# A change to a kernel

A Trainium2 kernel in raw Bass. Each change is traced through the code before it is run; then its result is given, and at the end why.

## The inputs

From the reference program:

~~~python
D_MODEL = 1024
BATCH = 1
SEQ = 1024
DEPTH = 2
GRID_W = 64
CTX_LEN = 256
EPS = 1e-6
Q_BLOCK = 128
ROPE_THETA = 10000.0
F32 = jnp.float32
POOL_WINDOWS = (2, 4, 8, 16)
POOL_GROUP = D_MODEL // 8
POOL_WIDTH = POOL_GROUP * len(POOL_WINDOWS)
DIFF_HEADS = 4
DIFF_HEAD_DIM = 64
DIFF_V_DIM = 2 * DIFF_HEAD_DIM
DIFF_QK_WIDTH = DIFF_HEADS * 2 * DIFF_HEAD_DIM
DIFF_WIDTH = DIFF_HEADS * DIFF_V_DIM
AB_IN_WIDTH = POOL_WIDTH + 2 * DIFF_QK_WIDTH + DIFF_WIDTH
AB_OUT_WIDTH = POOL_WIDTH + DIFF_WIDTH
MLA_HEADS = 16
MLA_NOPE = 64
MLA_ROPE = 32
MLA_QK = MLA_NOPE + MLA_ROPE
MLA_V = 64
MLA_Q_RANK = 384
MLA_KV_RANK = 256
FFN_HIDDEN = -(-(8 * D_MODEL) // (3 * 256)) * 256
N_AB = (DEPTH + 1) // 2
N_MLA = DEPTH // 2
kernel_name = "hybrid_pool_diffattn_mla_prefix_dit"
~~~

The reference program's inputs, by name, type and shape:

~~~text
x: float32 [1, 1024, 1024]
c: float32 [1, 1024]
ctx: float32 [1, 256, 1024]
c_ctx: float32 [1024]
mod_w: float32 [2, 1024, 6144]
mod_b: float32 [2, 6144]
norm_mix_g: float32 [2, 1024]
norm_ffn_g: float32 [2, 1024]
ffn_w_gate: float32 [2, 1024, 2816]
ffn_w_up: float32 [2, 1024, 2816]
ffn_w_down: float32 [2, 2816, 1024]
ab_w_in: float32 [1, 1024, 2048]
ab_w_out: float32 [1, 1024, 1024]
pool_w: float32 [1, 4, 128, 128]
pool_scale: float32 [1, 512]
diff_q_norm_g: float32 [1, 64]
diff_k_norm_g: float32 [1, 64]
diff_lam_q1: float32 [1, 64]
diff_lam_k1: float32 [1, 64]
diff_lam_q2: float32 [1, 64]
diff_lam_k2: float32 [1, 64]
diff_subln_g: float32 [1, 128]
mla_w_dq: float32 [1, 1024, 384]
mla_q_lat_g: float32 [1, 384]
mla_w_uq: float32 [1, 384, 1536]
mla_w_dkv: float32 [1, 1024, 288]
mla_kv_lat_g: float32 [1, 256]
mla_w_ukv: float32 [1, 256, 2048]
mla_q_norm_g: float32 [1, 96]
mla_k_norm_g: float32 [1, 96]
mla_w_out: float32 [1, 1024, 1024]
~~~

## The kernel

This version passes the check below. Parts that the changes do not touch are left out, as marked.

~~~python
from contextlib import ExitStack
import numpy as np
import concourse.bass as bass
from concourse import mybir
F32 = mybir.dt.float32
F32R = mybir.dt.float32r
ALU = mybir.AluOpType
ACT = mybir.ActivationFunctionType
AX = mybir.AxisListType
D = 1024
KT = D // 128
LAT, CTX = 1024, 256
T = LAT + CTX
# ... lines 14 to 18 left out
HEADS1, NOPE, ROPE, VD1 = 16, 64, 32, 64
QK1 = NOPE + ROPE
Q_RANK, KV_RANK = 384, 256
# ... lines 22 to 26 left out
BANK = 512
CHUNKS = ((0, 512), (512, 512), (1024, 256))
RANGES = ((0, LAT, 0), (LAT, T, 1))
TT = T // 128
QT = LAT // 128
VEC = {}
def _vec_columns():
    at = 0
# ... lines 35 to 57 left out
class Env:
# ... lines 59 to 61 left out
    def sbuf(self, ctx):
        return lambda name, shape, dt: ctx.enter_context(self.nc.sbuf_tensor(name, shape, dt))
# ... lines 64 to 67 left out
        def sem(name):
            self.live.append(self.nc.alloc_semaphore(name=name))
            return self.live[-1]
# ... lines 71 to 100 left out
    at = 0
# ... lines 102 to 109 left out
def attention0(e, qs, ks, vs, P, p1, pt, o_sb, sq, tmp, ahi, alo, pooled, mixp, w_out):
    nc, S = e.nc, e.scratch
    N, PT, RING_P = 10 * HEADS0, 6, 6
# ... lines 113 to 115 left out
        sb, sem = e.phase(ctx)
# ... lines 117 to 123 left out
        M0, CB, M1, TB, OB = 0, 2 * BANK, 2 * BANK + 2 * CTX, 5 * BANK, 7 * BANK
# ... lines 125 to 168 left out
                def values(h):
                    if h >= 2:
                        sp.wait_ge(s["pv"], 21 * (h - 1))
                    sp.dma_start(vs[:, h % 2, :, :].rearrange("p t v -> p (t v)"), S["v0"][h, :, :]).then_inc(s[f"v{h % 2}"], 16)
# ... lines 173 to 229 left out
                def turn(u):
                    J, k = pair_of(u)
                    if k == 0:
                        pe.wait_ge(s["comb"], 2 * J + 2)
                    bank_free(("u", u))
                    for x, key in enumerate(PAIRS0[J % 5][k]):
                        for y in range(2):
                            at = tbank(("u", u)) + x * 256 + y * 128
                            last = nc.tensor.transpose(e.ps[:, at:at + 128], P[:, (2 * J + y) % RING_P, key * 128:(key + 1) * 128],
                                                       e.ident[:])
                    last.then_inc(s["turn"], 1)
# ... lines 241 to 380 left out
                    nc.vector.tensor_tensor(sq[:, h % 2, 256 * p:256 * p + 256], o, o, ALU.mult).then_inc(s["sq"], 1)
# ... lines 382 to 454 left out
    for at, a, n in POOL_SEGS:
        sp.dma_start(u[:, g, at:at + n], e.scratch["u0"][g, :, a:a + n]).then_inc(e.pool_in[g], 16)
def pool_mixer(e, ahi, alo, residual, x_dram, pooled, parts, weights):
# ... lines 458 to 461 left out
    with ExitStack() as ctx:
        sb, sem = e.phase(ctx)
# ... lines 464 to 468 left out
        with nc.Block() as block:
# ... lines 470 to 481 left out
            def _(dve):
# ... lines 483 to 491 left out
                for g, w in enumerate(WINDOWS):
# ... lines 493 to 499 left out
                    while m < w:
                        dst = parts[2 * (g % 2) + m.bit_length() % 2]
# ... lines 502 to 551 left out
def heads1(e, cqh, cql, ckh, ckl, krt, ssb, spare):
    nc, S = e.nc, e.scratch
    KQ, KK = Q_RANK // 128, KV_RANK // 128
    NQ = HEADS1 * QK1
    OUTS = 8
# ... lines 557 to 560 left out
        at, taken = taken, taken + n
        ap = spare[:, at:at + n]
        return ap if len(shape) == 1 else ap.rearrange("p (a b) -> p a b", b=shape[1])
    sq, ra, rb = view(NQ), view(HEADS1, ROPE), view(HEADS1, ROPE)
# ... lines 565 to 568 left out
    at = (TT + 1) * ROPE
    krot = e.squares[:, at:at + TT * ROPE].rearrange("p (t f) -> p t f", f=ROPE)
    with ExitStack() as ctx:
        sb, sem = e.phase(ctx)
        kn, wqh = sb("h1_kn", [128, 4, NQ], F32), sb("h1_wqh", [128, 3, KQ, BANK], F32R)
        wkh, wkl = sb("h1_wkh", [128, 4, KK, BANK], F32R), sb("h1_wkl", [128, 4, KK, BANK], F32R)
# ... lines 575 to 577 left out
        at = e.ahead_at + 16 * NQ
# ... lines 579 to 589 left out
        stored = [sem(f"h1_stored{x}") for x in range(OUTS)]
        vstored = [sem(f"h1_vstored{x}") for x in range(2)]
        QB, KB, VBANK, TB = 0, 3 * BANK, (5 * BANK, 2 * BANK), 6 * BANK
        WORDER = (("q", 0), ("k", 0), ("q", 1), ("k", 1), ("q", 2), ("k", 2), ("k", 3))
        def raw(x):
            kind, n = WORDER[x]
            rows = KQ if kind == "q" else KK
            return qn[:, x % 4, 0:rows * BANK].rearrange("p (k f) -> p k f", f=BANK)
        def weight(x, low):
            kind, n = WORDER[x]
            return ((wqh, wql), (wkh, wkl))[kind == "k"][low][:, n, :, :]
        def split_at(kind, n):
            return WORDER.index((kind, n)) + 1
        TURNS = 8 * 9
# ... lines 604 to 616 stand in the diff
            @block.sync
            def _(sp):
# ... lines 619 to 628 left out
                def store_turn(t, u):
# ... lines 630 to 656 stand in the diff
                nc.gpsimd.tensor_scalar(gr[:, 0, :], gr[:, 0, :], QK1 ** -0.5, 1.0, ALU.mult, ALU.mult).then_inc(s["tab"], 1)
                pool.wait_ge(s["tab"], 1)
                for x, (dst, n) in enumerate(((tq, QT), (tk, TT))):
                    nc.gpsimd.tensor_tensor(dst, tk[:, 0:n, :], gr[:, x:x + 1, :].broadcast_to([128, n, 2 * ROPE]),
# ... lines 661 to 695 left out
            def _(pe):
                def project(out, t, ch, cl, wh, wl, n, kt):
                    a = slice(t * 128, (t + 1) * 128)
                    return products(nc, out, [(ch[:, k, a], cl[:, k, a], wh[:, n, k, :], wl[:, n, k, :]) for k in range(kt)])
                def query(t, n):
                    if t == 0:
                        pe.wait_ge(s["wlo"], split_at("q", n))
                    elif n == 0:
                        pe.wait_ge(s["qs"], 2 * t)
                    if t and n == 2:
                        pe.wait_ge(s["vlo"], 2 * t)
                    project(e.ps[:, QB + n * BANK:QB + (n + 1) * BANK], t, cqh, cql, wqh, wql, n, KQ).then_inc(s["unitq"], 1)
# ... lines 708 to 716 stand in the diff
                    if n == 0 and t:
                        pe.wait_ge(s["vlo"], 2 * t - 1)
                    if n == 1:
                        pe.wait_ge(s["qs"], 2 * min(t + 1, QT))
                        if t >= QT:
                            pe.wait_ge(s["vlo"], 2 * t)
                    project(e.ps[:, VBANK[n]:VBANK[n] + BANK], t, ckh, ckl, wkh, wkl, 2 + n, KK).then_inc(s["unitv"], 1)
                def turn(t, u):
# ... lines 725 to 727 left out
                    which, g = turn_source(n)
# ... lines 729 to 734 left out
                    if n >= WIDE:
                        pe.wait_ge(s["qs"], 2 * QT)
                    bank = turn_bank(n)
                    for x in range(2):
                        for y in range(2):
                            at = bank + x * 256 + y * 128
                            hd = 2 * (n % 8) + x
# ... lines 742 to 763 stand in the diff
                    act.wait_ge(e.pre_w[x] if x < 2 else wfull[x], 16)
                    nc.scalar.activation(weight(x, 0), raw(x), ACT.Copy).then_inc(s["whi"], 1)
                def out(t, u):
                    n = turn_number(t, u)
                    if n is None or n % 2:
                        return
                    which, g = turn_source(n)
                    act.wait_ge(s["turn"], n + 1)
                    if n >= OUTS:
# ... lines 773 to 778 stand in the diff
                        act.wait_ge(s["ssk"], t)
                    nc.scalar.activation(sq[:, 0:NQ], e.ps[:, QB:QB + NQ], ACT.Square).then_inc(s["sqq"], 1)
                def square_k(t):
                    act.wait_ge(s["unitk"], 2 * t + 2)
                    if t < QT:
# ... lines 784 to 790 stand in the diff
                        act.wait_ge(s["rq"], t)
                    nc.scalar.activation(sdq, ssq, ACT.Sqrt, bias=epsq[:, t:t + 1], scale=1.0 / QK1).then_inc(s["sdq"], 1)
                def root_k(t):
                    act.wait_ge(s["ssk"], t + 1)
                    if t:
                        act.wait_ge(s["rk"], t)
                    nc.scalar.activation(sdk, ssk, ACT.Sqrt, bias=epsk[:, t:t + 1], scale=1.0 / QK1).then_inc(s["sdk"], 1)
                def value_high(t, n):
                    act.wait_ge(s["unitv"], 2 * t + n + 1)
                    if t:
                        act.wait_ge(vstored[n], 32 * t)
                    nc.scalar.activation(vh[:, n, :], e.ps[:, VBANK[n]:VBANK[n] + BANK], ACT.Copy, scale=rc[:, t:t + 1]).then_inc(s["vhi"], 1)
                for x in range(7):
                    split(x)
# ... lines 805 to 812 stand in the diff
                    if t < QT:
                        square_q(t)
                    out(t, 3)
# ... lines 816 to 829 stand in the diff
                    dve.wait_ge(s["whi"], x + 1)
                    nc.vector.tensor_tensor(weight(x, 1), raw(x), weight(x, 0).bitcast(F32), ALU.subtract).then_inc(s["wlo"], 1)
                def out(t, u):
                    n = turn_number(t, u)
                    if n is None or n % 2 == 0:
                        return
                    which, g = turn_source(n)
                    dve.wait_ge(s["turn"], n + 1)
                    if n >= OUTS:
                        dve.wait_ge(stored[n % OUTS], 16 * (n // OUTS))
                    nc.vector.tensor_scalar(turned(n), e.ps[0:QK1, turn_bank(n):turn_bank(n) + BANK],
                                            (qg, kg)[which == "k"][:, 0:1], None, ALU.mult).then_inc(s["out1"], 1)
# ... lines 842 to 849 left out
                def sum_k(t):
                    dve.wait_ge(s["sqk"], t + 1)
                    if t:
                        dve.wait_ge(s["sdk"], t)
                    nc.vector.tensor_reduce(ssk, sq[:, 0:2 * BANK].rearrange("p (h d) -> p h d", d=NOPE), AX.X, ALU.add)\
                      .then_inc(s["ssk"], 1)
                def scale_q(t, half):
# ... lines 857 to 865 left out
                    nc.vector.tensor_tensor(qn[:, t % 4, cols].rearrange("p (h d) -> p h d", d=QK1),
                                            e.ps[:, QB + cols.start:QB + cols.stop].rearrange("p (h d) -> p h d", d=QK1),
                                            rq[:, 8 * half:8 * half + 8].rearrange("p (h o) -> p h o", o=1)
                                            .broadcast_to([128, HEADS1 // 2, QK1]), ALU.mult).then_inc(s["qs"], 1)
                def scale_k(t):
                    dve.wait_ge(s["sdk"], t + 1)
                    if t >= 2:
                        dve.wait_ge(s["kr"], t - 1)
                        dve.wait_ge(s["ks"], t - 1)
                    nc.vector.reciprocal(rk[:, t % 2, :], sdk).then_inc(s["rk"], 1)
                    dve.wait_ge(s["rk"], t + 1)
                    nc.vector.tensor_scalar(rkr[:, t % 2, :], rk[:, t % 2, :], sw[:, t:t + 1], None, ALU.mult).then_inc(s["rkr"], 1)
# ... lines 878 to 884 stand in the diff
                    dve.wait_ge(s["vhi"], 2 * t + n + 1)
                    nc.vector.scalar_tensor_tensor(vl[:, n, :], e.ps[:, VBANK[n]:VBANK[n] + BANK], rc[:, t:t + 1], vh[:, n, :].bitcast(F32),
                                                   ALU.mult, ALU.subtract).then_inc(s["vlo"], 1)
# ... lines 888 to 890 left out
                nc.vector.tensor_scalar(wc, ssb[:, 0:TT], 1.0 / KV_RANK, EPS, ALU.mult, ALU.add).then_inc(s["pre"], 1)
                nc.vector.tensor_scalar(epsq, ssb[:, 16:16 + QT], 1.0 / Q_RANK, EPS, ALU.mult, ALU.add).then_inc(s["pre"], 1)
# ... lines 893 to 897 left out
                nc.vector.tensor_reduce(ssr, krb_sq(krt, sq), AX.X, ALU.add).then_inc(s["pre"], 1)
# ... lines 899 to 903 left out
                for x in range(7):
# ... lines 905 to 913 stand in the diff
                    if t < QT:
                        sum_q(t, 0)
                    out(t, 3)
                    if t < QT:
                        sum_q(t, 1)
                        scale_q(t, 0)
# ... lines 920 to 940 stand in the diff
        raw, rec, whole = sb("a1_raw", [128, LAT], F32), sb("a1_recip", [64, LAT], F32), sb("a1_whole", [128, LAT], F32)
# ... lines 942 to 957 stand in the diff
            def head(h, par, tiles, more=True):
                for kk in range(KS):
                    step(h, par, tiles, kk, more)
# ... lines 961 to 965 left out
        with nc.Block() as block:
            @block.sync
# ... lines 968 to 979 stand in the diff
                        sp.dma_start(vs[:, par, :, at:at + VD1].bitcast(F32),
                                     S["v1"][x, :, :, bass.ds(h * VD1, VD1)].rearrange("t p v -> p t v"))\
                          .then_inc(s[f"v{par}"], 16)
                def reciprocals(g):
# ... lines 984 to 986 left out
                    sp.dma_start(S["sum"].rearrange("o (p x) -> (o p) x", p=128), cols[:, :]).then_inc(s["row"], 16)
# ... lines 988 to 1001 stand in the diff
                for N in range(RING):
# ... lines 1003 to 1006 left out
            def _(pe):
                def aux(g, par, u, first=False):
                    bank = XB + (u % 2) * BANK
# ... lines 1010 to 1020 stand in the diff
                            pe.wait_ge(s["unit"], 1)
                    if not first:
                        pe.wait_ge(s["auxr"], g * AUX + u + 1)
                    elif u >= 4:
                        pe.wait_ge(s["auxr"], u - 1)
# ... lines 1026 to 1051 left out
                def value(h, par, kk, x):
# ... lines 1053 to 1065 left out
                def step(h, par, tiles, kk, more):
                    units = list(UNITS.get(kk, ())) if more else []
                    for x in range(2):
                        if kk < KS - 1:
                            scores(h, par, kk + 1, x)
                        elif more:
                            scores(h + 1, 1 - par, 0, x)
                        for u in units[x:x + 1]:
                            aux(h + 1, 1 - par, u)
                    value(h, par, kk, 0)
# ... lines 1076 to 1081 stand in the diff
                for x in range(2):
                    scores(0, 0, 0, x)
                walk(pe, step)
            def place(buf, par, tile):
                return buf[64 * par:64 * par + 64, bass.ds(tile, 1), 0:LAT].rearrange("p o t -> p (o t)")
            @block.vector
            def _(dve):
                def read_aux(g, par, u, first=False):
# ... lines 1090 to 1097 left out
                    if u < 16:
                        nc.vector.tensor_reduce(top[:, q:q + 1, c], e.ps[:, bank:bank + BANK], AX.X, ALU.max).then_inc(s["auxr"], 1)
                    else:
                        nc.vector.tensor_reduce(top[:, q:q + 2, c], e.ps[:, bank:bank + BANK].rearrange("p (q k) -> p q k", k=CTX),
                                                AX.X, ALU.max).then_inc(s["auxr"], 1)
                    if u == MAXES - 1:
# ... lines 1104 to 1131 stand in the diff
                    nc.vector.reciprocal(cols[:, :], sums[:, :]).then_inc(s["cols"], 1)
                def recip_last(g, x):
                    if x == 0:
                        dve.wait_ge(s["raw"], g + 2)
                        dve.wait_ge(s["whole"], g + 1)
# ... lines 1137 to 1145 left out
                nc.vector.tensor_copy(ident[:], e.ident[:]).then_inc(s["unit"], 1)
# ... lines 1147 to 1156 left out
            def _(act):
                def step(h, par, tiles, kk, more):
                    k = h * KS + kk
                    for x in range(2):
                        act.wait_ge(s["st"], k * 2 + x + 1)
                        if x == 0:
                            act.wait_ge(s["pv"], k + 1)
                        c = slice(x * BANK, (x + 1) * BANK)
# ... lines 1165 to 1190 stand in the diff
                    nc.scalar.activation(raw[:, :], e.ps[:, OB:OB + LAT], ACT.Copy).then_inc(s["raw"], 1)
# ... lines 1192 to 1202 stand in the diff
            @block.gpsimd
            def _(pool):
                def step(h, par, tiles, kk, more):
                    k = h * KS + kk
                    for x in range(2):
                        pool.wait_ge(s["exp"], k * 4 + 2 * x + 2 + 8)
# ... lines 1209 to 1214 stand in the diff
                for par in range(2):
                    for dst, one in ((ks[QK1:QK1 + 1, par, 0, :], 1.0), (ks[QK1:QK1 + 1, par, 1, :], 0.0), (qs[QK1:QK1 + 1, par, 1, :], 0.0)):
                        nc.gpsimd.tensor_scalar(dst, zeros[:, 0:dst.shape[1]], one, 1.0, ALU.add, ALU.mult).then_inc(s["rows"], 1)
                    pool.wait_ge(s["rows"], 4 * par + 3)
# ... lines 1219 to 1227 stand in the diff
                    split_block(e, pool, mixp, 0, N, 1024)
def krb_sq(krt, sq):
    return sq[:, 0:TT * ROPE].rearrange("p (t f) -> p t f", f=ROPE)
def partial(nc, out, pairs, k0, k1):
# ... lines 1232 to 1237 left out
def mixer_ffn(e, name, stream, h, hi, lo, n_tok, w_out, w_ffn, layer, hidden, latents=None, out=None, mixp=None, split=0):
# ... lines 1239 to 1242 left out
    which = 2 * layer + 1
# ... lines 1244 to 1247 left out
    first = Piece(stream, slots(16, 4), 1)
# ... lines 1249 to 1254 left out
    UNITS = n * KT
    ST = 7 * BANK
    KV, KR, Q0 = 2, 2, 3
    with ExitStack() as ctx:
        sb, sem = e.phase(ctx)
# ... lines 1260 to 1264 left out
        if latents:
            sq, tmp = sb(f"{name}_sq", [128, 2, BANK], F32), sb(f"{name}_tmp", [128, 3, BANK], F32)
# ... lines 1267 to 1269 left out
            raw_row, whole = [vraw[:, 0, :]], vraw[:, 0, 0:BANK]
        else:
            at = -(-nc.sbuf_base // 32) * 32
            whole = sb(f"{name}_whole", [128, KT // 2, 6, BANK], F32)
# ... lines 1274 to 1276 left out
            sq, junk = whole[:, 2, 4:6, :], whole[:, 3, 4:6, :].rearrange(flat)
# ... lines 1278 to 1293 left out
        if latents:
            e.ahead = nc.alloc_sbuf_tensor_at("h1_qn", [128, 4, NQ1], F32, offset=e.ahead_at)
            t = {x: sem(f"{name}_t_{x}") for x in ("sq", "acc", "sum", "rms", "rstd", "bc", "tmp", "nhi", "nwhole", "lo0", "lo1",
                                                   "chunk", "lsq", "hi", "lo", "kr", "add", "lsum", "turn", "krt", "ss", "spill")}
            cqh, cql, ckh, ckl, krt, ssb = latents
# ... lines 1299 to 1304 left out
            TB = 6 * BANK
        else:
            stored = sem(f"{name}_stored")
# ... lines 1308 to 1366 left out
                def load(p, i, j, at):
                    load_block(e, sp, p, i, j, w_ffn[bass.ds(at, 1), :, :].rearrange("o p f -> p (o f)"))
# ... lines 1369 to 1462 left out
                    nc.gpsimd.tensor_tensor(wl[:, slot(pos), :], of, wh[:, slot(pos), :].bitcast(F32), ALU.subtract).then_inc(s["half"], 1)
# ... lines 1464 to 1705 left out
                def turn(c):
                    a, w = CHUNKS[c]
                    pe.wait_ge(t["kr"], c + 1)
                    if c:
                        pe.wait_ge(t["krt"], c)
                    for y in range(w // 128):
                        last = nc.tensor.transpose(e.ps[:, TB + y * 128:TB + (y + 1) * 128],
                                                   part[:, a + y * 128:a + (y + 1) * 128], e.ident[:])
                    last.then_inc(t["turn"], 1)
# ... lines 1715 to 1924 left out
                def recip(d, x):
                    y = part_tiles(x)
                    dve.wait_ge(d["rms"], x + 1)
                    nc.vector.reciprocal(rstd[:, y[0]:y[-1] + 1], rms[:, y[0]:y[-1] + 1]).then_inc(d["rstd"], 1)
# ... lines 1929 to 2162 left out
                def turned(c):
                    a, w = CHUNKS[c]
                    dve.wait_ge(t["turn"], c + 1)
                    src = e.ps[:, TB:TB + w].rearrange("p (t f) -> p t f", f=128)
                    nc.vector.tensor_copy(krt[:, a // 128:(a + w) // 128, :], src[:, :, 0:ROPE]).then_inc(t["krt"], 1)
# ... lines 2168 to 2204 left out
        e.nc.vector.scalar_tensor_tensor(junk, rows, 1.0, cond[c], ALU.mult, ALU.mult, accum_out=out[:, c:c + 1]).then_inc(done, 1)
def front(e, hi, lo, x, qs, ks):
    nc, S = e.nc, e.scratch
    V, K, Q, U = V0, K0, Q0_, U0
    PEMODS, FIRST, MODS, LATER, RAW = 8, 8, 16, 24, 2
    H = HEADS0
    with ExitStack() as ctx:
        sb, sem = e.phase(ctx)
# ... lines 2213 to 2220 left out
        whole = tmp[:, 3, :]
        at = -(-nc.sbuf_base // 32) * 32
        sq = sb("f_sq", [128, 2, 768], F32)
# ... lines 2224 to 2226 left out
        FOUTS = 5
# ... lines 2228 to 2245 left out
        stored = [sem(f"f_stored{y}") for y in range(FOUTS)]
# ... lines 2247 to 2249 left out
        UNITS = 3 * KT
# ... lines 2251 to 2288 left out
                def store_v(t):
                    slot = ordinal["v", t] % FOUTS
                    sp.wait_ge(s["vcopy"], t + 1)
                    dst = S["v0"].rearrange("h p (t v) -> t p h v", v=VD0)
                    for y in range(2):
                        sp.dma_start(dst[t, :, 2 * y:2 * y + 2, :], oh[:, slot, y * 256:y * 256 + 256].rearrange("p (h v) -> p h v", h=2)
                                     .bitcast(F32)).then_inc(stored[slot], 16)
                def store_turn(n):
                    j, u, slot = n % 10 // 2, n % 2, ordinal["t", n] % FOUTS
                    dst = S["k0" if n < 10 else "q0"]
                    sp.wait_ge(s["lo"], n + 1)
                    for y, buf in enumerate((oh, ol)):
                        sp.dma_start(dst[2 * u:2 * u + 2, y, :, 256 * j:256 * j + 256].rearrange("h p t -> p h t"),
                                     buf[:, slot, :].rearrange("p (h t) -> p h t", h=2).bitcast(F32))\
                          .then_inc(stored[slot], 16)
# ... lines 2304 to 2560 left out
                def value_high(t):
                    o = ordinal["v", t]
                    act.wait_ge(s["proj"], place[V, t] + 1)
                    if o >= FOUTS:
                        act.wait_ge(stored[o % FOUTS], 32 * (o // FOUTS))
                    nc.scalar.activation(oh[:, o % FOUTS, :].bitcast(F32), e.ps[:, bank(V, t):bank(V, t) + BANK], ACT.Copy).then_inc(s["vcopy"], 1)
# ... lines 2567 to 2674 left out
                def recip(c):
                    y = part_tiles(c)
                    dve.wait_ge(s["rms"], c + 1)
                    nc.vector.reciprocal(rstd[:, y[0]:y[-1] + 1], rms[:, y[0]:y[-1] + 1]).then_inc(s["rstd"], 1)
# ... lines 2679 to 2804 left out
def _walk0():
# ... lines 2806 to 2810 left out
    turns, outs, rows = {}, [], {}
# ... lines 2812 to 2837 left out
def program(nc, dram, out):
# ... lines 2839 to 2841 left out
    with top:
        sb = e.sbuf(top)
        def sem(name):
            return top.enter_context(nc.semaphore(name))
        e.scratch = {n: nc.dram_tensor("scratch_" + n, shape, dt, kind="Internal").ap() for n, shape, dt in (
# ... lines 2847 to 2850 left out
        e.ps = top.enter_context(nc.psum_tensor("ps", [128, 8 * BANK], F32))
# ... lines 2852 to 2854 left out
        e.mod = sb("mod", [128, DEPTH * 48, 2], F32)
# ... lines 2856 to 2861 stand in the diff
        e.raw_full = [sem(f"raw_full{i}") for i in range(4)]
        e.split_hi, e.split_done, e.w_used = sem("split_hi"), sem("split_done"), sem("w_used")
        def rings(ctx, slots=4, width=1024, split=True):
            new = e.sbuf(ctx)
            e.ahead_at = -(-nc.sbuf_base // 32) * 32 + 4 * AHEAD
# ... lines 2867 to 2883 left out
        ks = [at_left(f"a0_k{x}", 139264 - 30720 * x, [128, 2, 2, T], F32R) for x in range(2)]
        qs = [at_left(f"a0_q{x}", 159744 - 30720 * x, [128, 2, T], F32R) for x in range(2)]
        with ExitStack() as c:
# ... lines 2887 to 2889 left out
            lo = nc.alloc_sbuf_tensor_at("mix0_lo", [128, KT, T], F32R, offset=at)
            front(e, hi, lo, x, qs[0], ks[0])
        late = ExitStack()
        h = late.enter_context(nc.sbuf_tensor("residual0", [128, KT, T], F32, side="right"))
        at, size = nc.sbuf_top, 4 * LAT * Q_RANK // 128
# ... lines 2895 to 2900 stand in the diff
                hi, lo = acts(c2, "mixed0")
                P, p1 = at_left("a0_p", 0, [128, 6, T], F32), at_left("a0_p1", 30720, [128, T], F32)
                sq, vs = at_left("a0_sq", 194560, [128, 2, T], F32), at_left("a0_v", 61440, [128, 2, TT, VD0], F32)
                pt = at_left("a0_pt", 169984, [128, 6, BANK], F32)
                o_sb, tmp = at_left("a0_o", 182272, [128, 2, T], F32), at_left("a0_tmp", 192512, [128, 2, 256], F32)
                gated_at, ring_at = 102400, 102400 + 8 * T
# ... lines 2907 to 2925 left out
                ckh, ckl = hid[:, 0:2, :], hid[:, 2:4, :]
# ... lines 2927 to 2934 left out
        with ExitStack() as c:
            hi, lo = acts(c, "o1", LAT)
            ring_at = -(-nc.sbuf_base // 32) * 32
# ... lines 2938 to 3011 left out
    for name, key in (("mod_b", "mod_b"), ("mix_g", "norm_mix_g"), ("ffn_g", "norm_ffn_g"), ("pool_scale", "pool_scale"),
                      ("subln_g", "diff_subln_g"), ("qlat_g", "mla_q_lat_g"), ("kvlat_g", "mla_kv_lat_g")):
        put(name, _feature_major(A[key]))
    for name, key in (("q_g0", "diff_q_norm_g"), ("k_g0", "diff_k_norm_g")):
        put(name, np.tile(A[key][0], 2)[:, None])
    for name, key in (("q_g1", "mla_q_norm_g"), ("k_g1", "mla_k_norm_g")):
# ... lines 3018 to 3042 left out
~~~

## The check

Each version is built for the chip and then run in the instruction-level simulator with its race detector on. The run must end, and the outputs must be finite and agree with the reference within bounds. A version can fail by a data race, a semaphore race, a deadlock, NaN or inf, wrong values, a read of memory that it has not written, or a refusal by the build. The simulator fills memory that was never written with NaN and refuses most reads of bytes that still belong to an earlier tile.

## Change 1, to the kernel above

~~~diff
--- before.py
+++ after.py
@@ -604,13 +604,24 @@
         def turn_number(t, u):
             n = 8 * t + u - 20
             return n if 0 <= n < TURNS else None
+        def by_act(n):
+            return n >= TURNS - 16 and n % 2 == 0
         def turn_source(n):
             return ("k" if n >= 64 or n // 8 % 2 else "q"), n // 16
-        WIDE = 8 * QT - 20
+        WIDE, LAST = 8 * QT - 20, TURNS - 8
         def turned(n):
             return (even, odd)[n % 2][:, n // 2 % (OUTS // 2), :]
         def turn_bank(n):
-            return TB + n % 2 * BANK if n < WIDE else (TB, TB + BANK, QB, QB + BANK)[(n - WIDE) % 4]
+            if WIDE <= n < WIDE + 8 or n >= LAST:
+                return (TB, TB + BANK, QB, QB + BANK)[(n - WIDE) % 4]
+            return TB + n % 2 * BANK
+        def store(n):
+            which, g = turn_source(n)
+            u8 = n % 8
+            to = S[which + "1"][2 * u8:2 * u8 + 2, :, 256 * g:256 * g + 256].rearrange("h d t -> d h t")
+            return to, turned(n).rearrange("p (h t) -> p h t", h=2)
+        def key_bank(t):
+            return QB if t == TT - 1 else KB
         def turn_before(n):
             return max((m for m in range(n) if turn_bank(m) == turn_bank(n)), default=None)
         with nc.Block() as block:
@@ -630,27 +641,33 @@
                     n = turn_number(t, u)
                     if n is None:
                         return
-                    which, g = turn_source(n)
-                    dst = S[which + "1"]
+                    if by_act(n):
+                        return
                     sp.wait_ge(s[f"out{n % 2}"], n // 2 + 1)
-                    u8 = n % 8
-                    to = dst[2 * u8:2 * u8 + 2, :, 256 * g:256 * g + 256].rearrange("h d t -> d h t")
-                    sp.dma_start(to, turned(n).rearrange("p (h t) -> p h t", h=2)).then_inc(stored[n % OUTS], 16)
+                    sp.dma_start(*store(n)).then_inc(stored[n % OUTS], 16)
                 def store_v(t, half):
                     n = 2 * t + half
                     sp.wait_ge(s["vlo"], n + 1)
                     for x, buf in enumerate((vh, vl)):
                         sp.dma_start(S["v1"][x, t, :, half * BANK:(half + 1) * BANK], buf[:, n % 2, :].bitcast(F32))\
                           .then_inc(vstored[n % 2], 16)
-                for t in range(TT + 2):
+                def first_head():
+                    sp.wait_ge(stored[0], 16 * (TURNS // OUTS))
+                    sp.wait_ge(s["unitq"], 3 * QT)
+                    load_stage(e, sp, 0)
+                for t in range(TT - 1):
                     for u in range(8):
                         store_turn(t, u)
-                        if t < TT and u in (4, 6):
+                        if u in (4, 6):
                             store_v(t, u // 6)
-                for x in range(OUTS):
-                    sp.wait_ge(stored[x], 16 * (TURNS // OUTS))
-                for x in range(2):
-                    sp.wait_ge(vstored[x], 32 * TT)
+                for half in range(2):
+                    store_v(TT - 1, half)
+                for t in range(TT - 1, TT + 2):
+                    for u in range(8):
+                        store_turn(t, u)
+                        if turn_number(t, u) == LAST + 5:
+                            first_head()
+                e.stored, e.vstored = [(x, 16 * (TURNS // OUTS)) for x in stored], [(x, 32 * TT) for x in vstored]
             @block.gpsimd
             def _(pool):
                 pool.wait_ge(s["cons"], 32)
@@ -708,9 +725,13 @@
                 def key(t, n):
                     if t == 0:
                         pe.wait_ge(s["wlo"], split_at("k", n))
+                    elif n == 0 and t < TT - 1:
+                        pe.wait_ge(s["ks"], t)
                     elif n == 0:
-                        pe.wait_ge(s["ks"], t)
-                    project(e.ps[:, KB + n * BANK:KB + (n + 1) * BANK], t, ckh, ckl, wkh, wkl, n, KK).then_inc(s["unitk"], 1)
+                        pe.wait_ge(s["out0"], WIDE // 2 + 4)
+                        pe.wait_ge(s["out1"], WIDE // 2 + 4)
+                    at = key_bank(t) + n * BANK
+                    project(e.ps[:, at:at + BANK], t, ckh, ckl, wkh, wkl, n, KK).then_inc(s["unitk"], 1)
                 def value(t, n):
                     if t == 0:
                         pe.wait_ge(s["wlo"], split_at("k", 2 + n))
@@ -742,22 +763,26 @@
                             last = nc.tensor.transpose(e.ps[0:QK1, at:at + 128],
                                                        src[:, (2 * g + y) % 4, hd * QK1:(hd + 1) * QK1], e.ident[:])
                     last.then_inc(s["turn"], 1)
-                for t in range(TT + 2):
+                for t in range(TT - 1):
                     for n in range(3):
                         if t < QT:
                             query(t, n)
                         turn(t, n)
                     for n in range(2):
-                        if t < TT:
-                            key(t, n)
+                        key(t, n)
                         turn(t, 3 + n)
-                    if t < TT:
-                        value(t, 0)
+                    value(t, 0)
                     turn(t, 5)
                     turn(t, 6)
-                    if t < TT:
-                        value(t, 1)
+                    value(t, 1)
                     turn(t, 7)
+                for n in range(2):
+                    key(TT - 1, n)
+                for n in range(2):
+                    value(TT - 1, n)
+                for t in range(TT - 1, TT + 2):
+                    for u in range(8):
+                        turn(t, u)
             @block.scalar
             def _(act):
                 def split(x):
@@ -773,6 +798,9 @@
                         act.wait_ge(stored[n % OUTS], 16 * (n // OUTS))
                     nc.scalar.activation(turned(n), e.ps[0:QK1, turn_bank(n):turn_bank(n) + BANK],
                                          ACT.Copy, scale=(qg, kg)[which == "k"][:, 0:1]).then_inc(s["out0"], 1)
+                    if by_act(n):
+                        act.wait_ge(s["out0"], n // 2 + 1)
+                        act.dma_start(*store(n)).then_inc(stored[n % OUTS], 16)
                 def square_q(t):
                     act.wait_ge(s["unitq"], 3 * t + 3)
                     if t:
@@ -784,7 +812,8 @@
                         act.wait_ge(s["ssq"], 2 * t + 2)
                     else:
                         act.wait_ge(s["ssk"], t)
-                    nc.scalar.activation(sq[:, 0:2 * BANK], e.ps[:, KB:KB + 2 * BANK], ACT.Square).then_inc(s["sqk"], 1)
+                    at = key_bank(t)
+                    nc.scalar.activation(sq[:, 0:2 * BANK], e.ps[:, at:at + 2 * BANK], ACT.Square).then_inc(s["sqk"], 1)
                 def root_q(t):
                     act.wait_ge(s["ssq"], 2 * t + 2)
                     if t:
@@ -805,8 +834,8 @@
                 act.wait_ge(s["pre"], 5)
                 nc.scalar.activation(sw, wc, ACT.Sqrt).then_inc(s["sw"], 1)
                 act.wait_ge(s["rc"], 1)
-                for t in range(TT + 2):
-                    if 1 <= t <= TT:
+                for t in range(TT - 1):
+                    if t:
                         root_k(t - 1)
                     for u in range(3):
                         out(t, u)
@@ -816,14 +845,24 @@
                     if t < QT:
                         root_q(t)
                     out(t, 4)
-                    if t < TT:
-                        square_k(t)
-                        value_high(t, 0)
+                    square_k(t)
+                    value_high(t, 0)
                     out(t, 5)
                     out(t, 6)
-                    if t < TT:
-                        value_high(t, 1)
+                    value_high(t, 1)
                     out(t, 7)
+                root_k(TT - 2)
+                square_k(TT - 1)
+                for n in range(2):
+                    value_high(TT - 1, n)
+                for u in range(2):
+                    out(TT - 1, u)
+                root_k(TT - 1)
+                for u in range(2, 8):
+                    out(TT - 1, u)
+                for t in (TT, TT + 1):
+                    for u in range(8):
+                        out(t, u)
             @block.vector
             def _(dve):
                 def split(x):
@@ -878,7 +917,7 @@
                     if t >= 4:
                         dve.wait_ge(s["turn"], 16 * (t // 2) - 16)
                     nc.vector.tensor_tensor(kn[:, t % 4, :].rearrange("p (h d) -> p h d", d=QK1)[:, :, 0:NOPE],
-                                            e.ps[:, KB:KB + 2 * BANK].rearrange("p (h d) -> p h d", d=NOPE),
+                                            e.ps[:, key_bank(t):key_bank(t) + 2 * BANK].rearrange("p (h d) -> p h d", d=NOPE),
                                             rk[:, t % 2, :].rearrange("p (h o) -> p h o", o=1).broadcast_to([128, HEADS1, NOPE]),
                                             ALU.mult).then_inc(s["ks"], 1)
                 def value_low(t, n):
@@ -905,9 +944,9 @@
                     split(x)
                 dve.wait_ge(s["sw"], 1)
                 nc.vector.reciprocal(rc, sw).then_inc(s["rc"], 1)
-                for t in range(TT + 2):
+                for t in range(TT - 1):
                     out(t, 0)
-                    if 1 <= t <= TT:
+                    if t:
                         scale_k(t - 1)
                     out(t, 1)
                     out(t, 2)
@@ -920,21 +959,33 @@
                     out(t, 4)
                     if t < QT:
                         scale_q(t, 1)
-                    if t < TT:
-                        value_low(t, 0)
+                    value_low(t, 0)
                     out(t, 5)
-                    if t < TT:
-                        sum_k(t)
+                    sum_k(t)
                     out(t, 6)
-                    if t < TT:
-                        value_low(t, 1)
+                    value_low(t, 1)
                     out(t, 7)
+                scale_k(TT - 2)
+                sum_k(TT - 1)
+                for n in range(2):
+                    value_low(TT - 1, n)
+                for u in range(4):
+                    out(TT - 1, u)
+                scale_k(TT - 1)
+                for u in range(4, 8):
+                    out(TT - 1, u)
+                for t in (TT, TT + 1):
+                    for u in range(8):
+                        out(t, u)
+def load_stage(e, sp, h):
+    for name, at, n, done in (("k1", 0, T, e.stage_k), ("q1", T, LAT, e.stage_q)):
+        sp.dma_start(e.stage[0:QK1, at:at + n], e.scratch[name][bass.ds(h, 1), :, :].rearrange("o p t -> p (o t)")).then_inc(done, 16)
 def attention1(e, oh, ol, residual, mixp, w_out, ring_at):
     nc, S = e.nc, e.scratch
     with ExitStack() as ctx:
         sb, sem = e.phase(ctx)
-        qs = nc.alloc_sbuf_tensor_at("a1_q", [128, 2, 2, LAT], F32R, offset=ring_at)
-        ks = nc.alloc_sbuf_tensor_at("a1_k", [128, 2, 2, T], F32R, offset=ring_at + 16 * LAT)
+        ks = nc.alloc_sbuf_tensor_at("a1_k", [128, 2, 2, T], F32R, offset=ring_at)
+        qs = nc.alloc_sbuf_tensor_at("a1_q", [128, 2, 2, LAT], F32R, offset=ring_at + 16 * T)
         vs = sb("a1_v", [128, 2, TT, 3 * VD1], F32R)
         p = sb("a1_p", [128, 2, LAT], F32)
         ph, pl = sb("a1_ph", [128, 2, LAT], F32R), sb("a1_pl", [128, 2, LAT], F32R)
@@ -942,16 +993,18 @@
         top, neg = sb("a1_top", [128, QT, 3], F32), sb("a1_negmax", [128, QT], F32R)
         ident = sb("a1_ident", [128, 128], F32R)
         sums, cols = sb("a1_sums", [128, LAT // 128], F32), sb("a1_cols", [128, LAT // 128], F32)
-        s = {x: sem("a1_" + x) for x in ("unit", "zero", "k0", "k1", "q0", "q1", "qkhi", "qklo", "v0", "v1", "rows", "aux", "auxr", "neg", "st", "exp", "pl",
+        assert nc.sbuf_base <= e.stage_at
+        s = {x: sem("a1_" + x) for x in ("begun", "unit", "zero", "qkhi", "qklo", "v0", "v1", "rows", "aux", "auxr", "neg", "st", "exp", "pl",
                                          "pv", "raw", "sums", "cols", "row", "rec", "last", "whole", "ohi", "out", "x")}
         OB, XB = 4 * BANK, 6 * BANK
         KS, MAXES = TT, 20
         AUX = MAXES + 2
-        UNITS = {2: range(0, 4), 3: range(4, 7), 4: range(7, 10), 5: range(10, 13), 6: range(13, 16), 7: range(16, 20), 8: range(20, 22)}
-        def whole_keys(par, a, b):
-            return ks[0:QK1, par, 1, a:b].bitcast(F32)
-        def whole_queries(par, a, b):
-            return qs[0:QK1, par, 1, a:b].bitcast(F32)
+        UNITS = {0: range(0, 3), 1: range(3, 5), 2: range(5, 8), 3: range(8, 11), 4: range(11, 14), 5: range(14, 16), 6: range(16, 18),
+                 7: range(18, 20), 8: range(20, 22)}
+        def whole_keys(a, b):
+            return e.stage[0:QK1, a:b]
+        def whole_queries(a, b):
+            return e.stage[0:QK1, T + a:T + b]
         def unit(u):
             return (u // 2, u % 2) if u < 16 else (2 * (u - 16), 2)
         def walk(eng, step):
@@ -968,12 +1021,11 @@
             def _(sp):
                 free_at_start(sp, [(s["auxr"], 2), (s["exp"], 8), (s["pv"], 2), (s["raw"], 1),
                                    (s["whole"], 1), (s["ohi"], 1), (s["out"], 1), (s["neg"], 1)])
-                def load(h, par, first):
-                    if not first:
-                        sp.wait_ge(s["st"], h * 2 * KS - 2 * KS)
-                    sp.dma_start(whole_keys(par, 0, T), S["k1"][bass.ds(h, 1), :, :].rearrange("o p t -> p (o t)")).then_inc(s[f"k{par}"], 16)
-                    sp.dma_start(whole_queries(par, 0, LAT), S["q1"][bass.ds(h, 1), :, :].rearrange("o p t -> p (o t)"))\
-                      .then_inc(s[f"q{par}"], 16)
+                sp.sem_inc(s["begun"], 1)
+                def keys_and_queries(h):
+                    sp.wait_ge(s["qklo"], h * 2)
+                    load_stage(e, sp, h)
+                def values(h, par, first=False):
                     if not first:
                         sp.wait_ge(s["pv"], h * KS - KS + 2)
                     for x, at in ((0, 0), (1, 2 * VD1)):
@@ -988,14 +1040,19 @@
                     sp.wait_ge(s["row"], g * 16 + 16)
                     sp.wait_ge(s["whole"], g + 1)
                     sp.dma_start(rec[:, :], S["sum"].broadcast_to([64, LAT])).then_inc(s["rec"], 16)
-                load(0, 0, True)
-                load(1, 1, True)
+                for x, n in (*e.vstored, *e.stored):
+                    sp.wait_ge(x, n)
+                values(0, 0, True)
+                values(1, 1, True)
+                keys_and_queries(1)
                 for k in range(KT):
                     sp.dma_start(residual[:, k, :], S["h"][k, :, :]).then_inc(s["x"], 16)
                 with each(sp, HEADS1 // 2 - 1) as i:
-                    load(i * 2 + 2, 0, False)
+                    keys_and_queries(i * 2 + 2)
+                    values(i * 2 + 2, 0)
                     reciprocals(i * 2)
-                    load(i * 2 + 3, 1, False)
+                    keys_and_queries(i * 2 + 3)
+                    values(i * 2 + 3, 1)
                     reciprocals(i * 2 + 1)
                 reciprocals(HEADS1 - 2)
                 sp.wait_ge(s["st"], 2 * KS * HEADS1)
@@ -1010,11 +1067,11 @@
                     if first:
                         bank = (XB, XB + BANK, OB, OB + BANK)[u % 4]
                     if u == 0:
-                        pe.wait_ge(s["qkhi"], g * 5 + 3)
+                        pe.wait_ge(s["qkhi"], g * 4 + 2)
                     if u == 8:
-                        pe.wait_ge(s["qkhi"], g * 5 + 4)
+                        pe.wait_ge(s["qkhi"], g * 4 + 3)
                     if u == 16:
-                        pe.wait_ge(s["qkhi"], g * 5 + 5)
+                        pe.wait_ge(s["qkhi"], g * 4 + 4)
                     if u == MAXES:
                         pe.wait_ge(s["neg"], g + 2)
                         if first:
@@ -1076,6 +1133,7 @@
                     for u in units[2:]:
                         aux(h + 1, 1 - par, u)
                     value(h, par, kk, 1)
+                pe.wait_ge(s["begun"], 1)
                 for u in range(AUX):
                     aux(0, 0, u, True)
                 pe.wait_ge(s["rows"], 8)
@@ -1104,28 +1162,39 @@
                         dve.wait_ge(s["auxr"], g * AUX + MAXES + 2)
                         nc.vector.tensor_reduce(neg[:, :], top[:, :, :], AX.X, ALU.max, negate=True).then_inc(s["neg"], 1)
                 def step(h, par, tiles, kk, more):
-                    if tiles[1] is not None and kk == 1:
-                        recip(h - 1)
+                    if more and kk == 0:
+                        high_parts(h, h + 1, 1 - par)
                     if more:
                         for u in UNITS.get(kk, ()):
                             if u == 0:
                                 dve.wait_ge(s["neg"], h + 2)
                             read_aux(h + 1, 1 - par, u)
-                    if more and kk == 3:
+                    if more and kk == 0:
                         keys_low(h + 1, 1 - par)
-                    if more and kk == 5:
+                    if tiles[1] is not None and kk == 1:
+                        recip(h - 1)
+                    if more and kk == 1:
                         queries_low(h + 1, 1 - par)
-                    if tiles[1] is not None and kk == 6:
+                    if tiles[1] is not None and kk == 5:
                         dve.wait_ge(s["rec"], h * 16)
                         divide(h - 1, 1 - par)
-                    if tiles[1] is not None and kk == 9:
+                    if tiles[1] is not None and kk == 8:
                         low(h - 1, 1 - par, tiles[1])
+                def high_parts(h, g, par):
+                    if not isinstance(h, int) or h:
+                        dve.wait_ge(s["st"], h * 2 * KS)
+                    dve.wait_ge(e.stage_k, g * 16 + 16)
+                    nc.vector.tensor_copy(ks[0:QK1, par, 0, 0:LAT], whole_keys(0, LAT)).then_inc(s["qkhi"], 1)
+                    dve.wait_ge(e.stage_q, g * 16 + 16)
+                    for a in (0, BANK):
+                        nc.vector.tensor_copy(qs[0:QK1, par, 0, a:a + BANK], whole_queries(a, a + BANK)).then_inc(s["qkhi"], 1)
+                    nc.vector.tensor_copy(ks[0:QK1, par, 0, LAT:T], whole_keys(LAT, T)).then_inc(s["qkhi"], 1)
                 def keys_low(g, par):
-                    dve.wait_ge(s["qkhi"], g * 5 + 5)
-                    nc.vector.tensor_tensor(ks[0:QK1, par, 1, :], whole_keys(par, 0, T), ks[0:QK1, par, 0, :].bitcast(F32),
+                    dve.wait_ge(s["qkhi"], g * 4 + 4)
+                    nc.vector.tensor_tensor(ks[0:QK1, par, 1, :], whole_keys(0, T), ks[0:QK1, par, 0, :].bitcast(F32),
                                             ALU.subtract).then_inc(s["qklo"], 1)
                 def queries_low(g, par):
-                    nc.vector.tensor_tensor(qs[0:QK1, par, 1, :], whole_queries(par, 0, LAT), qs[0:QK1, par, 0, :].bitcast(F32),
+                    nc.vector.tensor_tensor(qs[0:QK1, par, 1, :], whole_queries(0, LAT), qs[0:QK1, par, 0, :].bitcast(F32),
                                             ALU.subtract).then_inc(s["qklo"], 1)
                 def recip(g):
                     dve.wait_ge(s["sums"], g * 16 + 16)
@@ -1165,26 +1234,10 @@
                         b = e.ps[:, (kk % 2) * 2 * BANK + x * BANK:(kk % 2) * 2 * BANK + (x + 1) * BANK]
                         nc.scalar.activation(ph[:, kk % 2, c], b, ACT.Exp).then_inc(s["exp"], 1)
                         nc.scalar.activation(p[:, kk % 2, c], b, ACT.Exp).then_inc(s["exp"], 1)
-                        if more and kk == 1:
-                            keys_high(h + 1, 1 - par, x * BANK, x * BANK + BANK)
-                            if x == 1:
-                                queries_high(h + 1, 1 - par, 0)
-                        if more and kk == 2 and x == 0:
-                            queries_high(h + 1, 1 - par, BANK)
-                    if more and kk == 3:
-                        keys_high(h + 1, 1 - par, LAT, T)
                     if kk == 0 and tiles[1] is not None:
                         copy_out(h - 1)
-                    if kk == 9 and tiles[1] is not None:
+                    if kk == 8 and tiles[1] is not None:
                         high(h - 1, 1 - par, tiles[1])
-                def keys_high(g, par, a, b):
-                    if a == 0:
-                        act.wait_ge(s[f"k{par}"], (g - par) * 8 + 16)
-                    nc.scalar.activation(ks[0:QK1, par, 0, a:b], whole_keys(par, a, b), ACT.Copy).then_inc(s["qkhi"], 1)
-                def queries_high(g, par, a):
-                    if a == 0:
-                        act.wait_ge(s[f"q{par}"], (g - par) * 8 + 16)
-                    nc.scalar.activation(qs[0:QK1, par, 0, a:a + BANK], whole_queries(par, a, a + BANK), ACT.Copy).then_inc(s["qkhi"], 1)
                 def copy_out(g):
                     act.wait_ge(s["pv"], g * KS + KS + 2)
                     act.wait_ge(s["whole"], g + 1)
@@ -1192,11 +1245,14 @@
                 def high(g, par, tile):
                     act.wait_ge(s["whole"], g + 2)
                     nc.scalar.activation(place(oh, par, tile), whole[64 * par:64 * par + 64, :], ACT.Copy).then_inc(s["ohi"], 1)
-                for x in range(2):
-                    keys_high(0, 0, x * BANK, x * BANK + BANK)
-                for x in range(2):
-                    queries_high(0, 0, x * BANK)
-                keys_high(0, 0, LAT, T)
+                for x, n in e.vstored:
+                    act.wait_ge(x, n)
+                act.wait_ge(e.stage_k, 16)
+                nc.scalar.activation(ks[0:QK1, 0, 0, 0:LAT], whole_keys(0, LAT), ACT.Copy).then_inc(s["qkhi"], 1)
+                act.wait_ge(e.stage_q, 16)
+                for a in (0, BANK):
+                    nc.scalar.activation(qs[0:QK1, 0, 0, a:a + BANK], whole_queries(a, a + BANK), ACT.Copy).then_inc(s["qkhi"], 1)
+                nc.scalar.activation(ks[0:QK1, 0, 0, LAT:T], whole_keys(LAT, T), ACT.Copy).then_inc(s["qkhi"], 1)
                 walk(act, step)
                 copy_out(HEADS1 - 1)
                 high(HEADS1 - 1, 1, HEADS1 // 2 - 1)
@@ -1209,6 +1265,8 @@
                         c = slice(x * BANK, (x + 1) * BANK)
                         nc.gpsimd.tensor_tensor(pl[:, kk % 2, c], p[:, kk % 2, c], ph[:, kk % 2, c].bitcast(F32),
                                                 ALU.subtract).then_inc(s["pl"], 1)
+                for x, n in e.stored:
+                    pool.wait_ge(x, n)
                 zeros = p[:].rearrange("p x t -> p (x t)")[QK1:QK1 + 1, :]
                 nc.gpsimd.memset(zeros, 0.0).then_inc(s["zero"], 1)
                 pool.wait_ge(s["zero"], 1)
@@ -1219,9 +1277,9 @@
                     nc.gpsimd.tensor_scalar(vs[:, par, :, VD1:2 * VD1], e.sel[:, 2:2 + VD1].rearrange("p (o v) -> p o v", o=1)
                                             .broadcast_to([128, TT, VD1]), 1.0, 1.0, ALU.mult, ALU.mult).then_inc(s["rows"], 1)
                     pool.wait_ge(s["rows"], 4 * par + 4)
-                pool.wait_ge(s["qkhi"], 5)
-                for whole, hi, lo in ((whole_keys(0, 0, T), ks[0:QK1, 0, 0, :], ks[0:QK1, 0, 1, :]),
-                                      (whole_queries(0, 0, LAT), qs[0:QK1, 0, 0, :], qs[0:QK1, 0, 1, :])):
+                pool.wait_ge(s["qkhi"], 4)
+                for whole, hi, lo in ((whole_keys(0, T), ks[0:QK1, 0, 0, :], ks[0:QK1, 0, 1, :]),
+                                      (whole_queries(0, LAT), qs[0:QK1, 0, 0, :], qs[0:QK1, 0, 1, :])):
                     nc.gpsimd.tensor_tensor(lo, whole, hi.bitcast(F32), ALU.subtract).then_inc(s["qklo"], 1)
                 walk(pool, step)
                 for N in range(RING):
@@ -2856,6 +2914,7 @@
         e.squares = sb("squares", [128, T], F32)
         e.gain = sb("gain", [128, 4, KT, 2], F32)
         e.consts, e.pre_k, e.pre_q = sem("consts"), sem("pre_k"), sem("pre_q")
+        e.stage_k, e.stage_q = sem("stage_k"), sem("stage_q")
         e.pre_w = [sem(f"pre_w{x}") for x in range(2)]
         e.pool_in = [sem(f"pool_in{g}") for g in range(len(WINDOWS))]
         e.pool_w, e.pool_edge, e.pool_zero = sem("pool_w"), sem("pool_edge"), sem("pool_zero")
@@ -2895,6 +2954,8 @@
         cqh, cql = (nc.alloc_sbuf_tensor_at(f"cq_{x}", [128, Q_RANK // 128, LAT], F32R, offset=at + y * size)
                     for y, x in enumerate(("hi", "lo")))
         spare = nc.alloc_sbuf_tensor_at("heads_spare", [128, 4096], F32, offset=at + 2 * size)
+        e.stage_at = at + size
+        e.stage = nc.alloc_sbuf_tensor_at("stage", [128, T + LAT], F32, offset=e.stage_at)
         with ExitStack() as c:
             hid = e.sbuf(c)("hidden0", [128, 4, T], F32R)
             with ExitStack() as c2:
~~~

### Trace

1. The hunks, in order.
- heads1 helpers: `by_act`, `LAST`, a new `turn_bank`, `store` and `key_bank` (tile 9 keys move to QB).
- heads1 sync: even turns from 56 leave SP. Final waits become `e.stored`/`e.vstored`. `first_head` loads `e.stage`.
- PE, ACT and DVE: loops stop at t = 8, with a hand-written tail for tile 9.
- attention1: `ks` and `qs` swap offsets. `whole_*` move to `e.stage`. Semaphores k0, k1, q0, q1 go and `begun` comes. `UNITS` starts at kk 0. qkhi goes from 5 to 4 per head.
- attention1: high parts move from ACT to DVE, and waits on `e.stored`/`e.vstored` are added.
- program: `stage_k`, `stage_q`, and `stage` at `at + size`.

2. Turn banks. TT=10, QT=8, TURNS=72, WIDE=44, LAST=64. Iteration t=8 gives n=44..51, rotating banks 6,7,0,1. n=52..63 use 6,7. n=64..71 rotate again, since (64-44)%4=0. Tile 9 keys go to banks 0,1. Are turns 50 and 51 still being read there? `pe.wait_ge(s["out0"], WIDE // 2 + 4)` is 26, the count after n=50, and out1 at 26 is after n=51. Closed.

3. Turn 66 overwrites bank 0. Are tile 9's keys consumed by then? Turns 64..71 transpose `kn` of tiles 8 and 9, produced by `scale_k(9)`, the 10th ks. That follows sdk 10, ssk 10 and sqk 10, so both readers of the bank precede it. The source wait of `turn` stands in left-out lines; the unchanged data dependence needs exactly that wait.

4. Tail deadlock. PE issues key(9), value(9), then turns 52 on. ACT runs root_k(8), square_k(9), value_high twice, out 52, then root_k(9). DVE runs scale_k(8), sum_k(9), value_low twice, outs 53 and 55, then scale_k(9).
- sum_k(9) needs sqk 10 and sdk 9, both earlier on ACT.
- value(9,0) needs vlo 17 and value(9,1) needs vlo 18, both from tile 8.
- value_high(9,n) needs vstored 288, from tile 8's stores.
- SP issues store_v(9) before turn stores 52 on.

kn slots: scale_k(8) and scale_k(9) wait turn 48, past the turns 40..47 that read tiles 4 and 5. No cycle.

5. Stores from ACT. n=56: `act.wait_ge(s["out0"], 29)`, then a DMA into stored[0]. Could SP's and ACT's increments of one semaphore mix? out(56) waits stored[0] at 112, so the seven SP stores have landed. out(64) waits 128. The totals of 144 hold for every slot. ACT is an HWDGE issuer, so the queue is legal.

6. `first_head` runs at n=69. stored[0] at 144 covers every turn with n%8=0, which is heads 0 and 1 across all five key groups and four query groups. The DRAM rows are complete. Stage is (1280+1024)*4 = 9216 bytes inside cql's 12288. cql's readers are the query matmuls, closed by unitq 24. The spare region is not touched.

7. Start of attention1. ACT waits stage_k 16, which only head 0's load can meet, because head 1's load waits qklo 2. Could PE run before SP's `free_at_start` increments? `begun` is raised after them and PE waits for it. Head 1's DMA overwrites stage after pool's two lows; pool had waited qkhi 4, so ACT's reads are covered too. `values(0)` and `values(1)` wait for the stored and vstored totals first.

8. Steady state, h=0: `high_parts(0,1,1)` waits stage_k 32. Middle trip h=5, g=6: st 100 is the last score of head 4, the former user of that parity; stage_k is 112. The four copies are keys 0:1024, queries 0:512, queries 512:1024, keys 1024:1280. aux u=0 waits g*4+2, u=8 waits +3, u=16 waits +4: each matches its operands. `keys_low` waits g*4+4 and then writes the low slot, unread since head 4. At h=15 `more` is false, so no part is made.

9. Does SP come round in time? Stage 3 is loaded after `reciprocals(0)`, which needs `recip(0)` in DVE step (1,1). qklo 6 also comes in step (1,1). Stage 3 is wanted at step (2,0). values(3) needs pv 22, twenty real ones plus the free two, which is head 1's end. No wait points forward.

10. PE at kk=0: aux 0 and 1 precede `value`, whose earlier output ACT's `copy_out` drains after two exps. Neither waits for aux 2. aux 2 needs the read of aux 0, which DVE does right after high_parts. `UNITS` covers 0..21 once. The final neg stays at kk 8.

11. Space and residual. The region from `at` holds 2*12288+16384 = 40960 bytes, the size of residual0. `assert nc.sbuf_base <= e.stage_at` bounds the left side. Where attention1's `residual` (32768 bytes) lies is left out. Were it on the right over that region, its eight DMAs would meet stage unordered; were it on the left, the assert would be under pressure. The printed lines do not decide this. How long phase semaphores such as stored live is also left out.

12. Weighing. The printed orderings close: banks, stage reuse, qkhi counts, the tail order and ACT's stores. The riskiest new access is the reload of stage for each head, closed by `sp.wait_ge(s["qklo"], h * 2)`. What stays open is the placement of stage against the residual, and the early writes by ACT and DVE while stores are in flight; a fault there would be an overlap race. The forecast is a pass with moderate confidence.

Verdict before the run: it passes the check (chance of passing: 57 in 100).

### Result

The version passed the check.

## Why change 1 passed

A near version failed with a semaphore race:

~~~text
SemaphoreRace: DVE (I-13643) increments semaphore 209:a1_auxr from 4 to 5 and is not ordered after PE (I-12326)'s wait for it >= 3, which can be met by SP (I-12130) (incremented it to 2) and also by this update: on hardware the wait may pass after either.
~~~

From that version to this one:

~~~diff
--- before.py
+++ after.py
@@ -995,5 +995,5 @@
         sums, cols = sb("a1_sums", [128, LAT // 128], F32), sb("a1_cols", [128, LAT // 128], F32)
         assert nc.sbuf_base <= e.stage_at
-        s = {x: sem("a1_" + x) for x in ("unit", "zero", "qkhi", "qklo", "v0", "v1", "rows", "aux", "auxr", "neg", "st", "exp", "pl",
+        s = {x: sem("a1_" + x) for x in ("begun", "unit", "zero", "qkhi", "qklo", "v0", "v1", "rows", "aux", "auxr", "neg", "st", "exp", "pl",
                                          "pv", "raw", "sums", "cols", "row", "rec", "last", "whole", "ohi", "out", "x")}
         OB, XB = 4 * BANK, 6 * BANK
@@ -1022,4 +1022,5 @@
                 free_at_start(sp, [(s["auxr"], 2), (s["exp"], 8), (s["pv"], 2), (s["raw"], 1),
                                    (s["whole"], 1), (s["ohi"], 1), (s["out"], 1), (s["neg"], 1)])
+                sp.sem_inc(s["begun"], 1)
                 def keys_and_queries(h):
                     sp.wait_ge(s["qklo"], h * 2)
@@ -1133,4 +1134,5 @@
                         aux(h + 1, 1 - par, u)
                     value(h, par, kk, 1)
+                pe.wait_ge(s["begun"], 1)
                 for u in range(AUX):
                     aux(0, 0, u, True)
~~~

The weakest point is the start of attention1. SP's `free_at_start` adds 2 to `auxr`, and PE's first-head waits, `elif u >= 4: pe.wait_ge(s["auxr"], u - 1)`, count on it: at u=4 the wait for 3 means SP's 2 plus one DVE read.

In the passing kernel, `load(0, 0, True)` stood after `free_at_start` on SP; ACT's first `keys_high` waited for that DMA and PE's aux 0 waited for `qkhi`. SP's increments therefore preceded PE's first aux. This change moves the first load into heads1's `first_head`, so `stage_k`, `stage_q` and `qkhi` no longer lead back to `free_at_start`.

`sp.sem_inc(s["begun"], 1)` after `free_at_start`, with `pe.wait_ge(s["begun"], 1)` before aux 0, restores the order. DVE reads only what PE has produced, so its increments follow too.

The near version lacks exactly these lines and the name. The message pairs PE's wait for 3 with SP's increment to 2 and DVE's from 4 to 5, the third read: without SP's 2, three reads alone could meet the wait. The rule is that an increment which the wait did not count, and which could help to meet it in place of one that it counted, must be ordered after the wait or after the increments that it counted; DVE's third read was ordered after neither the wait nor SP's increment. Counted by value, a late SP would only delay PE; that case was not run.

On a chip. No chip run of this version is shown, and a pass in the simulator leaves that open.

The trace in hindsight. The forecast was right. Step 7 decided it: it asked whether PE could run before SP's `free_at_start` increments and closed the question with `begun`, although step 12 ranked the stage reload as riskier.

Step 10 is false in "The final neg stays at kk 8": the reduction stands under `if u == MAXES - 1:`, u=19, which is in `7: range(18, 20)`, so kk 7. Its "after two exps" also undercounts: at kk 0 ACT issues two `ACT.Exp` activations for each of the two halves, four in all, before `copy_out`. The step's finding is unaffected.

Step 3 in part, and the questions that step 11 left open, rested on left-out lines. The pass settles step 11's doubt, and step 12's about early writes, for the simulator: no race was reported between stage and the residual or the stores.

To carry over. When a phase's first load moves ahead of the instructions that preset its semaphores, check whether the waits on that load were what ordered those presets before the first counted wait, and find the line that orders them now.
